# A change to a kernel

A Trainium2 kernel in raw Bass. Each change is traced through the code before it is run; then its result is given, and at the end why.

## The inputs

From the reference program:

~~~python
D_MODEL = 1024
BATCH = 1
SEQ = 128
DEPTH = 1
DEC_BATCH = 1
DEC_SEQ = 256
PAST_LEN = 128
GRID_W = 64
M_HEADS = 16
M_HEAD_DIM = 64
M_INNER = M_HEADS * M_HEAD_DIM
M_GROUPS = 2
M_STATE = 128
M_CONV = 5
M_CHUNK = 128
M_XBC = M_INNER + 2 * M_GROUPS * M_STATE
M_COLS = M_INNER + M_XBC + 2 * M_HEADS
R_HEADS = 16
R_HEAD_DIM = 64
R_INNER = R_HEADS * R_HEAD_DIM
R_DECAY_RANK = 64
R_ICLR_RANK = 64
R_GATE_RANK = 128
R_COLS = 3 * R_INNER + 2 * R_DECAY_RANK + 2 * R_ICLR_RANK + R_GATE_RANK
R_SPLITS = (R_INNER, 2 * R_INNER, 3 * R_INNER, 3 * R_INNER + 2 * R_DECAY_RANK,
            3 * R_INNER + 2 * R_DECAY_RANK + 2 * R_ICLR_RANK)
MIX_WIDTH = M_INNER + R_INNER
IN_COLS = M_COLS + R_COLS
E_GROUPS = 4
E_PER_GROUP = 8
N_EXPERTS = E_GROUPS * E_PER_GROUP
E_TOP_K = 2
D_EXPERT = 256
NORM_EPS = 1e-6
GN_EPS = 64e-5
kernel_name = "hybrid_ssd_rwkv7_hmoe_diffusion_step"
~~~

The reference program's inputs, by name, type and shape:

~~~text
x_prompt: float32 [1, 128, 1024]
x_sample: float32 [1, 256, 1024]
state_ssm_fwd: float32 [1, 1, 16, 64, 128]
state_ssm_bwd: float32 [1, 1, 16, 64, 128]
state_wkv_fwd: float32 [1, 1, 16, 64, 64]
state_wkv_bwd: float32 [1, 1, 16, 64, 64]
c: float32 [1, 1024]
c_ctx: float32 [1024]
w_ada: float32 [1, 1024, 6144]
b_ada: float32 [1, 6144]
norm1_w: float32 [1, 1024]
w_in: float32 [1, 1024, 6048]
m_conv_w: float32 [1, 5, 1536]
m_conv_b: float32 [1, 1536]
m_dt_bias: float32 [1, 2, 16]
m_a_log: float32 [1, 2, 16]
m_d_skip: float32 [1, 16]
m_norm_w: float32 [1, 1024]
r_mu: float32 [1, 3456]
r_w0: float32 [1, 2, 1024]
r_w_up: float32 [1, 2, 64, 1024]
r_a0: float32 [1, 2, 1024]
r_a_up: float32 [1, 2, 64, 1024]
r_g_up: float32 [1, 128, 1024]
r_k_k: float32 [1, 1024]
r_k_a: float32 [1, 1024]
r_r_k: float32 [1, 16, 64]
r_ln_w: float32 [1, 1024]
r_ln_b: float32 [1, 1024]
w_out: float32 [1, 2048, 1024]
norm2_w: float32 [1, 1024]
moe_w_grp: float32 [1, 1024, 4]
moe_b_grp: float32 [1, 4]
moe_w_exp: float32 [1, 1024, 32]
moe_b_exp: float32 [1, 32]
moe_w_gate: float32 [1, 32, 1024, 256]
moe_w_up: float32 [1, 32, 1024, 256]
moe_w_down: float32 [1, 32, 256, 1024]
final_norm_w: float32 [1024]
~~~

## The kernel

This version passes the check below. Parts that the changes do not touch are left out, as marked.

~~~python
from contextlib import ExitStack
import concourse.bass as bass
from concourse import mybir
ALU = mybir.AluOpType
ACT = mybir.ActivationFunctionType
AX = mybir.AxisListType
F32 = mybir.dt.float32
I32 = mybir.dt.int32
U32 = mybir.dt.uint32
ds = bass.ds
P = 128
D = 1024
KT = D // P
NTILE = 3
T = NTILE * P
GRID = 64
BLK = 512
# ... lines 18 to 21 left out
RT = 27
RING = 3
NEG_C = -0.6065306597126334
NE, EG, EPG, DE = 32, 4, 8, 256
CH = 64
NG = NE * CH // P
N_OVER = (2 * T - 1) // CH
N_OV = -(-N_OVER * CH // P)
N_GROUPS = NG + N_OV
N_CHUNKS = N_GROUPS * P // CH
V0 = dict(b_ada=0, norm1=48, conv_w=56, conv_b=116)
V1 = dict(mu=0, w0=27, a0=43, k_k=59, k_a=67, r_k=75, ln_w=83, ln_b=91, norm2=99, m_norm=107)
V1N = 115
ADA_N = [0, 1, 2, 3, 5, 7, 9, 10, 12, 13, 15, 16]
ADA_COLS = [0, 1, 2, 3, 6, 7, 8, 9, 4, 5, 10, 11]
X_N, Z_N, R = [4, 6, 8], [11, 14], 17
N_BLOCKS = R + 7
OFF = {1: ((0, 0), (1, 1)), 2: ((1, 0), (0, 1))}
class Chain:
    def __init__(self, eng, sem):
        self.eng, self.sem, self.n = eng, sem, 0
    def did(self, ins):
        ins.then_inc(self.sem, 1)
        self.n += 1
        return self.n
    def wait(self, n=None):
        self.eng.wait_ge(self.sem, self.n if n is None else n)
    def do(self, ins):
        self.did(ins)
        self.wait()
class LoopChain:
    def __init__(self, eng, sem, i, per):
        self.eng, self.sem, self.i, self.per, self.n = eng, sem, i, per, 0
    def did(self, ins):
        ins.then_inc(self.sem, 1)
        self.n += 1
        return self.n
    def wait(self, n=None):
        self.eng.wait_ge(self.sem, self.i * self.per + (self.n if n is None else n))
    def do(self, ins):
        self.did(ins)
        self.wait()
    def end(self):
        assert self.n == self.per, (self.n, self.per)
def program(nc, a, out):
    ctx = ExitStack()
    with ctx:
        def sb(name, shape, dt=F32):
            return ctx.enter_context(nc.sbuf_tensor(name, shape, dt))
        def sem(name):
            return ctx.enter_context(nc.semaphore(name))
        ps = ctx.enter_context(nc.psum_tensor("ps", [P, 8, 512], F32))
        ident = sb("ident", [P, P])
        ones = sb("ones", [P, P])
        bones = sb("bones", [P, P])
        tri = sb("tri", [P, 4, P])
        lvl = sb("lvl", [P, 5, 2, 32])
        i32 = sb("i32", [P, 32])
        merge = sb("merge", [P, 3, 320])
        sel32 = sb("sel32", [P, 32])
        par = sb("par", [P, 6])
        rst = sb("rst", [P, 2, T])
        vrows = sb("vrows", [P, 2, P])
        crows = sb("crows", [16, P])
        pv0 = sb("pv0", [P, P])
        pv1 = sb("pv1", [P, P])
        cond = sb("cond", [P, KT, 32])
        mod = sb("mod", [P, 32, 2])
        aff1 = sb("aff1", [P, KT, 2])
        aff2 = sb("aff2", [P, KT, 2])
        mum = sb("mum", [P, 7, RT])
        kam = sb("kam", [P, KT])
        drow = sb("drow", [P, 32 + 32 + 16])
        stat = sb("stat", [P, 16])
        dt = sb("dt", [P, NTILE, 32])
        dtmp = sb("dtmp", [P, NTILE, 32])
        dtl = sb("dtl", [P, NTILE, 32])
        dtr = sb("dtr", [P, NTILE, 32])
        la = sb("la", [P, NTILE, 32])
        ecs = sb("ecs", [P, 288])
        wdt = sb("wdt", [P, KT, 32])
        ring_a = sb("ring_a", [P, RING * KT * BLK])
        um_a = sb("um_a", [P, RT, T])
        mixm = sb("mixm", [P, KT, T])
# ... lines 106 to 111 stand in the diff
        btm = misc[:, 9216:9984].rearrange("p (j c) -> p j c", j=NTILE)
        bct = misc[:, 9984:11520].rearrange("p (i t) -> p i t", i=4)
        scratch = sb("scratch", [P, 2048 + 2 * BLK])
        raw = scratch[:, 0:784].rearrange("p (b t) -> p b t", b=2)
        acc = scratch[:, 784:1568].rearrange("p (b t) -> p b t", b=2)
        adas = scratch[:, 2048:3072].rearrange("p (b c) -> p b c", b=2)
        ring_s = [ring_a[:, 4096 * i:4096 * (i + 1)] for i in range(RING)]
        st_tiles = um_a[:, :, :].rearrange("p i t -> p (i t)")[:, 18 * T:18 * T + 2048]
        st_in = st_tiles.rearrange("p (d i n) -> p d i n", d=2, i=8)
        st_out = st_tiles.rearrange("p (d i n) -> p d i n", d=2, i=8)
        msc = ring_s[2][:, 0:1536].rearrange("p (d i q) -> p d i q", d=2, i=6)
        yoff = ring_s[2][:, 1536:2048]
        st0 = ring_s[2][:, 2048:4096].rearrange("p (d c) -> p d c", d=2)
        xdw = scratch[:, 0:2048].rearrange("p (b c) -> p b c", b=2)
        st1 = xdw
        xd = scratch[:, 2048:3072].rearrange("p (b d c) -> p b d c", b=2, d=2)
        wkv_ld = st_tiles[0:64, :].rearrange("p (d c) -> p d c", d=2)
        hT_flat = hT[:, :, :].rearrange("p k t -> p (k t)")
        lam = mixm[:, :, :].rearrange("p k t -> p (k t)").rearrange("p (b i s) -> p b i s", b=NTILE, i=8)
        seg = misc[:, 0:3072].rearrange("p (b i s) -> p b i s", b=NTILE, i=8)
        sq = misc[:, 11520:12032]
        mstat = sb("mstat", [P, 24])
        def at(flat, o, *shape):
            names = "abcd"[:len(shape)]
            n = 1
            for x in shape:
                n *= x
# ... lines 139 to 145 stand in the diff
        ax = [at(r, 2048, 2, 192) for r in ring_s]
        xcT = [at(r, 2432, 2, 2, 32) for r in ring_s]
        xc = [at(r, 2560, 2, 2, 32) for r in ring_s]
        yc = [at(r, 2688, 2, 2, 32) for r in ring_s]
        w6 = [at(r, 2816, 2, 64) for r in ring_s]
        x6 = [at(r, 2944, 2, 64) for r in ring_s]
        rhs_s = [at(r, 3584, 4, 64) for r in ring_s]
        us = [at(r, 3840, 2, 2, 64) for r in ring_s]
        mamba_w = [at(r, 3072, BLK) for r in ring_s]
        um_flat = um_a[:, :, :].rearrange("p i t -> p (i t)")
        half_mix = [at(um_flat, (8 * T, 16 * T)[r // 3] + BLK * (r % 3), BLK) for r in range(6)]
        sg = at(misc, 0, 2, T)
        am = at(misc, 768, 2, T)
        cs = at(misc, 1536, 2, T)
        csm = at(misc, 2304, 2, T)
        e_m = csm
        e_p = at(misc, 3072, 2, T)
        e_i = at(misc, 4608, 2, T)
        kd = at(misc, 5376, 2, T)
        be = at(misc, 6144, 2, NTILE, P)
        kap = at(misc, 6912, 2, NTILE, P)
        arrs = [at(misc, 7680, 2, NTILE, 2, P), at(scratch, 0, 2, NTILE, 2, P)]
        kk = at(misc, 9600, T)
        kroot = at(misc, 9984, T)
        rb = at(misc, 10368, T)
        eps_gn = sb("eps_gn", [P, 1])
        eps_rms = sb("eps_rms", [P, 1])
        tiny = sb("tiny", [P, 1])
        btks = [at(misc, 10752, 4, P), at(scratch, 1536, 4, P)]
        ktks = [at(misc, 11264, 4, P), at(scratch, 2048, 4, P)]
        vtks = [at(misc, 11776, NTILE, P), at(scratch, 2560, NTILE, P)]
        y_c = at(hT_flat, 0, T)
        yc0 = at(hT_flat, 384, T)
        ysq_c = at(hT_flat, 768, T)
        pair = sb("pair", [P, 1682])
        v_c = at(pair, 0, T)
        g_cs = [at(pair, 384, T), at(misc, 3840, T)]
        vbs = [at(pair, 768, T), at(misc, 4224, T)]
        tot = at(pair, 1152, 2, NTILE)
        e_halfs = [at(pair, 1158 + 6 * i, 2, NTILE) for i in range(2)]
        r0ps = [at(pair, 1170 + 256 * i, 2, 2, 64) for i in range(2)]
        stw = sb("stw", [P, 3, P])
        states = sb("states", [P, 8, 2, 64])
# ... lines 189 to 195 stand in the diff
        vec_t = sem("conditions_and_vectors_transposed")
        half_ps = sem("mamba_half_products")
        half_rd = sem("mamba_half_read")
        half_w = sem("mamba_half_weighed_and_added")
        vec_ready = sem("vectors_ready")
        cond_ready = sem("cond_ready")
        ada_ps = sem("ada_in_psum")
        ada_sb = sem("ada_copied")
        ada_cols = sem("ada_columns_in_psum")
        s_cond = sem("conditions_loaded")
        rstd = sem("roots_ready")
        xn_ready = sem("x_normalised")
        xT_ps = sem("x_transposed")
        hT_ready = sem("h_ready")
        proj = sem("projection_in_psum")
        proj_read = sem("projection_read")
        conv_acc = sem("conv_summed")
        conv_out = sem("conv_silu_done")
        conv_T = sem("conv_transposed")
        conv_tm = sem("conv_token_major")
        mix0 = sem("mix_started")
        dve_c = sem("dve_steps")
        dve_r = sem("dve_mix_steps")
        act_c = sem("act_steps")
        dt_ps = sem("dt_in_psum")
        out_done = sem("outputs_written")
        masks_ready = sem("inverse_constants_ready")
        dt_in = sem("softplus_input_ready")
        dt_ln = sem("softplus_log_ready")
        la_ready = sem("la_ready")
        cs_ps = sem("mamba_products_in_psum")
        cs_exp = sem("decay_factors_ready")
        score_ok = sem("scores_and_carried_states_ready")
        st_loaded = sem("ssm_states_loaded")
        st0_ok = sem("ssm_states_ready")
        xdw_ok = sem("weighted_x_ready")
        cst_ps = sem("chunk_states_in_psum")
        cst_out = sem("prompt_states_copied")
        lam_ok = sem("masked_la_ready")
        seg_ps = sem("segment_sums_in_psum")
        seg_exp = sem("segment_decays_ready")
        g_ok = sem("decayed_scores_ready")
        y_ps = sem("mamba_y_in_psum")
        y_sb = sem("mamba_y_read")
        off_ps = sem("state_y_in_psum")
        off_rd = sem("state_y_read")
        gated = sem("mamba_y_gated")
        ysq = sem("mamba_squares_and_roots")
        mroot = sem("mamba_roots_ready")
        ynorm = sem("mamba_y_normalised")
        ynorm_d = sem("mamba_y_last_half_normalised")
        yT_ps = sem("mamba_y_transposed")
        yT_sb = sem("mamba_mix_ready")
        act_m = sem("act_mamba_steps")
        dve_l = sem("dve_mamba_loop_steps")
        up_loaded = sem("up_projections_loaded")
        wkv_loaded = sem("wkv_states_loaded")
        wkv_T = sem("wkv_states_transposed")
        wkv_ok = sem("wkv_states_ready")
        wd_ok = sem("low_rank_activated")
        aux_ps = sem("aux_in_psum")
        aux_act = sem("aux_read_by_act")
        aux_dve = sem("aux_read_by_dve")
        ksq_ok = sem("k_squared")
        exp_in = sem("decay_sums_ready")
        exp_ok = sem("decays_ready")
        tot_ok = sem("tile_sums_ready")
        ehalf_ok = sem("half_decays_ready")
        v_ok = sem("v_copied")
        ab_ok = sem("alpha_beta_ready")
        rb_ok = sem("bonus_ready")
        i4_ok = sem("identities_ready")
        inv_ps = sem("inverse_products_in_psum")
        inv_sb = sem("inverse_products_ready")
        inv_j = sem("inverse_parts_joined")
        gram_ps = sem("grams_in_psum")
        gram_rd = sem("grams_masked")
        x_ok = sem("inverse_level_ready")
        xT_ok = sem("inverse_level_transposed")
        pool_k = sem("key_steps")
        yl_ps = sem("level_y_in_psum")
        yl_ok = sem("level_y_ready")
        zl_ps = sem("level_z_in_psum")
        r0_ok = sem("wkv_start_states_ready")
        rhs_ps = sem("rhs_in_psum")
        rhs_ok = sem("rhs_ready")
        u_ps = sem("u_in_psum")
        u_ok = sem("u_ready")
        yo_ps = sem("wkv_y_in_psum")
        yo_rd = sem("wkv_y_read")
        ws_ps = sem("wkv_state_in_psum")
        yc_ok = sem("wkv_y_ready")
        ysq_ok = sem("wkv_y_squared")
        kr_ok = sem("key_lengths_inverted")
        yr_ok = sem("wkv_deviations_inverted")
        pair_ok = sem("wkv_pair_done")
        fin_T = sem("wkv_final_transposed")
        fin_sb = sem("wkv_final_copied")
        dve_w = sem("dve_wkv_steps")
        dve_p = sem("dve_preparation_steps")
# ... lines 296 to 304 stand in the diff
            eng.wait_ge(w_in_slot[slot_of(n)], 16 * fills(n))
        def block_before(n):
            return max(i for i in range(n) if slot_of(i) == slot_of(n))
        def block_used(eng, n):
            if n in ADA_N:
                eng.wait_ge(ada_ps, ADA_N.index(n) + 1)
            elif n in X_N:
                eng.wait_ge(proj, 4 * (X_N.index(n) + 1))
            elif n in Z_N:
                eng.wait_ge(proj, XBC + 3 * (Z_N.index(n) + 1))
            else:
                eng.wait_ge(proj, XBC + 6 + 4 * (n - R) + 3)
        def ada_bank(i):
            return 4 + i % 2 if i < 4 else 7
        w_in_v = a["w_in"][0].rearrange("(k p) c -> p k c", p=P)
        w_ada_v = a["w_ada"][0].rearrange("(k p) c -> p k c", p=P)
        def block_source(n):
            if n in ADA_N:
                c = ADA_COLS[ADA_N.index(n)]
                return w_ada_v[:, :, BLK * c:BLK * (c + 1)]
            if n in X_N:
                c = D + BLK * X_N.index(n)
            elif n in Z_N:
                c = BLK * Z_N.index(n)
            else:
                c = RC + BLK * (n - R - 1 if n > R else 6)
                return w_in_v[:, :, c:min(c + BLK, RC + RT * P)]
            return w_in_v[:, :, c:c + BLK]
        QUADS = [(q, j) for q in range(2) for j in range(NTILE)]
        TILES = [24, 25, 26] + list(range(24))
        UNIT_AT = {5 + u: u for u in range(12)}
        OFF_AT = {11: (0, 1), 13: (0, 2), 16: (1, 1), 17: (1, 2)}
        def block_of(p):
            return (R, p) if p < 3 else (R + 1 + (p - 3) // 4, (p - 3) % 4)
        def unit(u):
            q, j = QUADS[u % 6]
            return u // 6, q, j
        def seg_banks(s):
            return 2 + 2 * ((s - 5) % 2)
        def off_banks(s):
            return seg_banks(s - 1)
        def y_place(u):
            return ps[:, 6 + u % 2, 0:256]
        TJ = ((1, 2), (0, 0), (2, 1))
        UNITS = ((0, 1), (1, 2), (0, 0), (1, 0))
        MEAN, VAR, KSQ, W_UP, A_UP, V_T, G_UP, BE_T, KAP_T, BONUS = 0, 1, 2, 3, 5, 7, 8, 9, 10, 11
        def aux_bank(c, n, width):
            return ps[:, 6 + n % 2 if c < 0 or (c == 7 and n >= KSQ) else 6, 0:width]
        def aux_free(pe, c, n):
            if n == MEAN:
                pe.wait_ge(aux_dve, c * 2 + 2)
            elif n == VAR:
                pe.wait_ge(aux_dve, c * 2 + 3)
            elif c < 0:
                if n > KSQ:
                    pe.wait_ge(aux_act, c * 10 + (10 + n - 2))
            elif c == 7 and n == KSQ + 1:
                pe.wait_ge(half_rd, 6)
            else:
                pe.wait_ge(aux_act, c * 10 + (10 + n - 1))
            return aux_bank(c, n, T)
        def keep_warm(pe, place, n):
            for _ in range(n):
                pe.matmul(place, ident[:, :], ident[:, :], start=True, stop=True)
        def warm_up(pe):
            def tiled(n, k, m, width):
                for i in range(n):
                    r, c = k * i % P, m * i % P
                    pe.matmul(ps[c:c + m, 3 * (i % 2), 0:width], ident[r:r + k, 0:m], ident[r:r + k, 0:width],
                              start=True, stop=True, tile_position=(r, c), skip_group_check=True)
            keep_warm(pe, ps[:, 3, 0:P], 16)
            tiled(16, 64, 64, 64)
            tiled(32, 32, 32, 32)
            tiled(12, 64, P, 64)
            tiled(12, P, 64, 64)
            tiled(12, P, P, 64)
        def aux_there(eng, c, n):
            eng.wait_ge(aux_ps, c * 12 + (12 + n + 1))
        def prep_pe(pe, c, n):
            o = aux_free(pe, c, n)
# ... lines 385 to 387 left out
            elif n < V_T:
# ... lines 389 to 391 left out
                pe.matmul(o, stw[64 * d:64 * d + 64, i, :], um_a[64 * d:64 * d + 64, 24 + i, :],
# ... lines 393 to 398 left out
            elif n == G_UP:
                pe.matmul(o, stw[:, 2, :], um_a[:, 26, :], start=True, stop=True).then_inc(aux_ps, 1)
# ... lines 401 to 496 left out
        def mamba_block(eng, n):
            i = n % RING
            eng.wait_ge(w_in_slot[i], 16 * (sum(slot_of(n) == i for n in range(N_BLOCKS)) + n // RING + 1))
        def mamba_out(pe, c, k):
# ... lines 501 to 506 left out
            pe.matmul(ps[:, 7, :], mixm[:, k, P * (r // 2):P * (r // 2) + P], mamba_w[n % RING],
                      start=(k == 0), stop=(k == KT - 1)).then_inc(half_ps, 1)
# ... lines 509 to 666 left out
        def exps_act(act, c, b, which=(0, 1, 2)):
# ... lines 668 to 746 left out
        def tile_of(i):
            return um_a[:, ds(i, 1), :].rearrange("p a t -> p (a t)")
# ... lines 749 to 910 left out
        um_f = um_a[:, :, :].rearrange("p i t -> p (i t)")
        xgT = at(um_f, 2048, 2, KT, P)
# ... lines 913 to 916 left out
        wr = at(pair, 0, KT, 36)
# ... lines 918 to 951 left out
        wgu = [[[(at(h, 0, 2, KT, DE), 0, KT)] for h in half],
# ... lines 953 to 958 left out
        def gate_up_source(name, e, k0, kn):
            return a[name][0, ds(e, 1)].rearrange("a (p k) f -> p (a k f)", k=KT)[:, DE * k0:DE * (k0 + kn)]
# ... lines 961 to 1003 left out
        wout_in = [wout0_in] + w_in_slot
        def wout_ready(eng, k):
            for i, (v, k0, n) in enumerate(WOUT):
                if k == k0 + n - 1 or k == k0:
                    eng.wait_ge(wout_in[i], 16 if i == 0 else 16 * (sum(slot_of(n) == i - 1 for n in range(N_BLOCKS)) + 16 + 1))
# ... lines 1009 to 1034 left out
        def rows_T(pe, n):
# ... lines 1036 to 1038 left out
            for k in range(KT):
# ... lines 1040 to 1043 left out
        def gate_up(pe, n, b, before=2):
# ... lines 1045 to 1047 left out
            for k in range(KT):
                for x in range(2):
                    h = slice(CH * x, CH * x + CH)
                    mm = pe.matmul(ps[h, 2 + b, :], xgT[:, b, k, h], gate_up_tile(b, x, k), start=(k == 0),
                                   stop=(k == KT - 1), tile_position=(0, CH * x), skip_group_check=True)
# ... lines 1053 to 1056 left out
                pe.wait_ge(ht_rd, m)
            for k in range(2):
                mm = pe.transpose(ps[:, 4, P * k:P * k + P], hid[:, b, P * k:P * k + P], ident[:, :])
            mm.then_inc(ht_ps, 1)
        def down_proj(pe, m, b):
            pe.wait_ge(ht_rd, m + 1)
            if late(m, 1):
                pe.wait_ge(yg_ok, m)
            for c in range(2):
                for k in range(2):
                    for x in range(2):
                        h = slice(CH * x, CH * x + CH)
                        mm = pe.matmul(ps[h, 5 + c, :], hidT[:, b, k, h], wdn[b][x][:, k, BLK * c:BLK * c + BLK],
                                       start=(k == 0), stop=(k == 1), tile_position=(0, CH * x), skip_group_check=True)
            mm.then_inc(dn_ps, 1)
        def select(dve, n):
            if late(n, 1):
                dve.tensor_scalar(srel, srel, float(P), None, ALU.subtract).then_inc(sel_c, 1)
            else:
                dve.tensor_copy(srel, slots).then_inc(sel_c, 1)
            dve.wait_ge(sel_c, n * 2 + 1)
            for j in range(NTILE):
                ins = dve.tensor_scalar(pick[:, j, :], irow, srel[:, 0, j:j + 1], None, ALU.is_equal)
            ins.then_inc(sel_c, 1)
            dve.wait_ge(sel_c, n * 2 + 2)
            for j in range(NTILE):
                ins = dve.scalar_tensor_tensor(pick[:, j, :], irow, srel[:, 1, j:j + 1], pick[:, j, :], ALU.is_equal, ALU.add)
            ins.then_inc(sel_ok, 1)
        def rows_copy(dve, n, b, before=2):
            dve.wait_ge(xt_ps, n + 1)
            if late(n, 2):
                dve.wait_ge(gu_ps, n - (before - 1))
            dve.tensor_copy(xgT[:, b, :, :].rearrange("p (g k) t -> p g (k t)", g=2), ps[:, 0:2, :]).then_inc(xt_rd, 1)
        def hidden_mul(dve, m, b, before=2):
            dve.wait_ge(silu_ok, m + 1)
            if late(m, 2):
                dve.wait_ge(ht_ps, m - (before - 1))
            dve.tensor_tensor(hid[:, b, :], hs[:, b, :], ps[:, 2 + b, DE:2 * DE], ALU.mult).then_inc(hid_ok, 1)
        def hidden_copy(dve, m, b, before=2):
            dve.wait_ge(ht_ps, m + 1)
            if late(m, 2):
                dve.wait_ge(dn_ps, m - (before - 1))
            dve.tensor_copy(hidT[:, b, :, :].rearrange("p k t -> p (k t)"), ps[:, 4, 0:256]).then_inc(ht_rd, 1)
        def silu_gate(act, n, b, before=2):
            act.wait_ge(gu_ps, n + 1)
            if late(n, 2):
                act.wait_ge(hid_ok, n - (before - 1))
            act.activation(hs[:, b, :], ps[:, 2 + b, 0:DE], ACT.Silu).then_inc(silu_ok, 1)
        def expert_out(act, m, b, stores=None):
            act.wait_ge(dn_ps, m + 1)
            if late(m, 2):
                act.wait_ge(yst[b], (m - b) * 8 if stores is None else stores * 16)
            act.activation(yg[:, b, :].rearrange("p (c n) -> p c n", c=2), ps[:, 5:7, :], ACT.Copy).then_inc(yg_ok, 1)
            act.wait_ge(yg_ok, m + 1)
            act.dma_start(y_dram[ds(m * P, P), :], yg[:, b, :]).then_inc(yst[b], 16)
        def overflow(eng):
            eng.wait_ge(meta_ok, 1)
            return eng.value_load(meta_i[0:1, 0:1], min_val=1, max_val=N_OV)
        small_loads = [(vrows[0:48, 0, :], a["b_ada"].rearrange("a (t p) -> (a t) p", p=P)),
                (vrows[48:56, 0, :], a["norm1_w"].rearrange("a (t p) -> (a t) p", p=P)),
                (vrows[56:116, 0, :], a["m_conv_w"].rearrange("a j (t p) -> (a j t) p", p=P)),
                (vrows[116:128, 0, :], a["m_conv_b"].rearrange("a (t p) -> (a t) p", p=P)),
                (vrows[0:27, 1, :], a["r_mu"].rearrange("a (t p) -> (a t) p", p=P)),
                (vrows[27:43, 1, :], a["r_w0"].rearrange("a d (t p) -> (a d t) p", p=P)),
                (vrows[43:59, 1, :], a["r_a0"].rearrange("a d (t p) -> (a d t) p", p=P)),
                (vrows[59:67, 1, :], a["r_k_k"].rearrange("a (t p) -> (a t) p", p=P)),
                (vrows[67:75, 1, :], a["r_k_a"].rearrange("a (t p) -> (a t) p", p=P)),
                (vrows[75:83, 1, :], a["r_r_k"].rearrange("a (t h) n -> (a t) (h n)", h=2)),
                (vrows[83:91, 1, :], a["r_ln_w"].rearrange("a (t p) -> (a t) p", p=P)),
                (vrows[91:99, 1, :], a["r_ln_b"].rearrange("a (t p) -> (a t) p", p=P)),
                (vrows[99:107, 1, :], a["norm2_w"].rearrange("a (t p) -> (a t) p", p=P)),
                (vrows[107:115, 1, :], a["m_norm_w"].rearrange("a (t p) -> (a t) p", p=P)),
                (drow[:, 0:32], a["m_dt_bias"].rearrange("a d h -> a (d h)").broadcast_to([P, 32])),
                (drow[:, 32:64], a["m_a_log"].rearrange("a d h -> a (d h)").broadcast_to([P, 32])),
                (drow[:, 64:80], a["m_d_skip"].broadcast_to([P, 16]))]
        block = ctx.enter_context(nc.Block())
        @block.sync
        def _(sp):
            sp.dma_start(crows[0:8, :], a["c_ctx"].rearrange("(t p) -> t p", p=P)).then_inc(s_cond, 16)
            sp.dma_start(crows[8:16, :], a["c"].rearrange("a (t p) -> (a t) p", p=P)).then_inc(s_cond, 16)
# ... lines 1137 to 1143 stand in the diff
                if n == 2:
                    sp.dma_start(xt[:, 0, :], a["x_prompt"][0]).then_inc(s_x, 16)
                    sp.dma_start(xt[:, 1:3, :], a["x_sample"][0].rearrange("(j p) c -> p j c", p=P)).then_inc(s_x, 16)
                if n == X_N[0]:
                    sp.dma_start(wdt[:, :, :], w_in_v[:, :, DTC:DTC + 32]).then_inc(s_wdt, 16)
                if n == R + 1:
                    for d, name in enumerate(("state_ssm_fwd", "state_ssm_bwd")):
                        sp.dma_start(st_in[:, d], a[name][0, 0].rearrange("(i h) p n -> (h p) i n", h=2)).then_inc(st_loaded, 16)
                    for i, w in enumerate(ups):
                        sp.dma_start(stw[:, i, :], w[:, 0:P]).then_inc(up_loaded, 16)
                if n == R + 2:
                    for d in range(2):
                        sp.wait_ge(cst_out, d + 1)
                        sp.dma_start(out[2 + d][0, 0].rearrange("(i h) p n -> (h p) i n", h=2), st_out[:, d]).then_inc(out_done, 16)
                if n == R + 3:
                    sp.wait_ge(out_done, 32)
                    for d, name in enumerate(("state_wkv_fwd", "state_wkv_bwd")):
                        sp.dma_start(wkv_ld[:, d, :].rearrange("v (h n) -> v h n", h=16),
                                     a[name][0, 0].rearrange("h v n -> v h n")).then_inc(wkv_loaded, 16)
            sp.wait_ge(rconst, 1)
            zsrc = zrow[0:16, :].unsqueeze(1)
            sp.dma_start(y_dram[NG * P:N_GROUPS * P, :].rearrange("(p r) (s c) -> p (r s) c", p=16, c=P),
                         zsrc.to_broadcast([16, (N_GROUPS - NG) * D // 16, P])).then_inc(zero_ok, 16)
            def mamba_weights(n):
                if n >= RING:
                    sp.wait_ge(half_ps, n - RING + 1)
                r, k = n // KT, n % KT
                sp.dma_start(mamba_w[n % RING], a["w_out"][0, P * k:P * k + P, BLK * (r % 2):BLK * (r % 2) + BLK]
                             ).then_inc(w_in_slot[n % RING], 16)
            sp.wait_ge(proj, XBC + 6 + RT)
            sp.wait_ge(off_ps, 8)
            sp.wait_ge(wkv_T, 1)
            sp.wait_ge(out_done, 32)
            for n in range(RING):
                mamba_weights(n)
            for c in range(7):
                for n in range(8 * c - 13, 8 * c - 5):
                    if n >= RING:
                        mamba_weights(n)
                sp.wait_ge(aux_ps, c * 12 + 9)
                for i, w in enumerate(ups):
                    sp.dma_start(stw[:, i, :], w[:, c * P + P:c * P + 2 * P]).then_inc(up_loaded, 16)
            for n in range(6 * KT - 5, 6 * KT):
                mamba_weights(n)
            sp.wait_ge(half_ps, 6 * KT)
            sp.wait_ge(v_ok, 8)
            sp.wait_ge(ab_ok, 16)
            sp.wait_ge(aux_ps, 7 * 12 + 9)
            for i, (v, k, n) in enumerate(WOUT):
                if i == 3:
                    sp.wait_ge(yo_rd, 27)
                sp.dma_start(v, a["w_out"][0, D + P * k:D + P * (k + n)].rearrange("(k p) c -> p k c", p=P)).then_inc(wout_in[i], 16)
            sp.dma_start(brt[:, 0:4], a["moe_b_grp"].broadcast_to([P, 4])).then_inc(late_in, 16)
            sp.dma_start(brt[:, 4:36], a["moe_b_exp"].broadcast_to([P, 32])).then_inc(late_in, 16)
            sp.dma_start(wr[:, :, 0:4], a["moe_w_grp"][0].rearrange("(k p) c -> p k c", p=P)).then_inc(late_in, 16)
            sp.dma_start(wr[:, :, 4:36], a["moe_w_exp"][0].rearrange("(k p) c -> p k c", p=P)).then_inc(late_in, 16)
            x_row = [(x1[:, 0, :], a["x_prompt"][0]),
                     (x1[:, 1:3, :], a["x_sample"][0].rearrange("(j p) c -> p j c", p=P))]
            for dst, src in x_row:
                sp.dma_start(dst, src).then_inc(x_again, 16)
            sp.wait_ge(fin_sb, 2)
            for d in range(2):
                sp.dma_start(out[4 + d][0, 0].rearrange("h v n -> v h n"),
                             wkv_in[:, d, :].rearrange("v (h n) -> v h n", h=16)).then_inc(out_done, 16)
            sp.wait_ge(out_done, 16 * 4)
            sp.wait_ge(out_ps, 3)
            sp.wait_ge(late_in, 16 * 4)
            sp.dma_start(fnw, a["final_norm_w"].rearrange("(a c) -> a c", a=1).broadcast_to([P, D])).then_inc(late_in, 16)
            def gate_up_piece(b, x, piece, e):
                v, k0, kn = wgu[b][x][piece]
                for i, name in enumerate(("moe_w_gate", "moe_w_up")):
                    sp.dma_start(v[:, i].rearrange("p k f -> p (k f)"), gate_up_source(name, e, k0, kn)
                                 ).then_inc(gu_in[b], 16)
            def down_weights(b, x, e):
                sp.dma_start(wdn[b][x], a["moe_w_down"][0, e:e + 1].rearrange("a (k p) c -> p (a k) c", p=P)
                             ).then_inc(dn_in[b], 16)
            for x in range(2):
                gate_up_piece(0, x, 0, x)
            for x in range(2):
                down_weights(0, x, x)
# ... lines 1224 to 1248 left out
        def _(pool):
# ... lines 1250 to 1256 left out
            pool.memset(lvl_w, 0.0)
# ... lines 1258 to 1268 left out
            for l in range(5):
                b = 1 << l
                for up in range(2):
                    v = lvl_w[:, l, up, :].rearrange("p (n h b) -> p n h b", h=2, b=b)[:, :, up, :]
# ... lines 1273 to 1278 left out
            for q in range(4):
                r = slice(32 * q, 32 * q + 32)
                pool.tensor_copy(lvl[r, :, :, :].rearrange("p l u c -> p (l u) c"),
                                 lvl_w[r, :, :, r].rearrange("p l u c -> p (l u) c"))
# ... lines 1283 to 1307 left out
            pool.tensor_copy(v_c, um_a[:, 16, :]).then_inc(v_ok, 1)
            pool.wait_ge(off_ps, 8)
            pool.wait_ge(gated, 6)
            def keys(p):
                pool.wait_ge(aux_act, p * 10 + (A_UP + 1))
                k, r = um_a[:, p + 8, :], um_a[:, p, :]
# ... lines 1314 to 1328 left out
            slots_m = ring_a[:, :].rearrange("p (s x) -> p s x", s=RING)[:, :, 1536:2048].rearrange(
# ... lines 1330 to 1341 left out
            for c in range(7):
# ... lines 1343 to 1345 left out
                pool.tensor_copy(v_c, um_a[:, c + 17, :]).then_inc(v_ok, 1)
# ... lines 1347 to 1367 left out
        def _(pe):
# ... lines 1369 to 1404 left out
            for k in range(KT):
# ... lines 1406 to 1410 left out
            def project(n, c, t):
                for k in range(KT):
                    mm = pe.matmul(ps[:, t % 4 if isinstance(t, int) else t, 0:T],
                                   slot(n)[:, k, P * c:P * c + P], hT[:, k, :],
                                   start=(k == 0), stop=(k == KT - 1))
# ... lines 1416 to 1428 left out
            pe.wait_ge(hT_ready, KT)
# ... lines 1430 to 1445 left out
            for i in range(6):
# ... lines 1447 to 1450 left out
                for k in range(KT):
                    mm = pe.matmul(ps[:, i % 4, :], hT[:, k, P * j:P * j + P], slot(n)[:, k, :],
                                   start=(k == 0), stop=(k == KT - 1))
# ... lines 1454 to 1462 left out
            for j in range(NTILE):
                for k in range(KT):
                    mm = pe.matmul(ps[:, 7, 32 * j:32 * j + 32], hT[:, k, P * j:P * j + P], wdt[:, k, :],
                                   start=(k == 0), stop=(k == KT - 1))
# ... lines 1467 to 1488 left out
            def chunk_states(job):
# ... lines 1490 to 1501 left out
                else:
                    for grp in range(2):
                        mm = pe.matmul(ps[:, b + grp, :], btm[:, j, P * grp:P * grp + P],
                                       xdw[:, job % 2, BLK * grp:BLK * grp + BLK], start=True, stop=True)
# ... lines 1506 to 1536 left out
            def state_y(s):
                grp, j = OFF_AT[s]
                pe.wait_ge(seg_exp, UNIT_AT[s - 1] + 1)
                for i, (d, src) in enumerate(OFF[j]):
                    pe.matmul(ps[:, off_banks(s) + i, :], bct[:, 2 + grp, P * j:P * j + P],
                              (st0, st1)[src][:, d, BLK * grp:BLK * grp + BLK], start=True, stop=True).then_inc(off_ps, 1)
# ... lines 1543 to 1610 left out
            for k, j in steps:
# ... lines 1612 to 1617 left out
                for c in range(2):
                    mm = pe.matmul(ps[:, 2 * j + c, :], um_a[:, k, P * j:P * j + P], wout_tile(k)[:, BLK * c:BLK * c + BLK],
                                   start=(k == 0), stop=(k == KT - 1))
                if k == KT - 1:
                    mm.then_inc(out_ps, 1)
            pe.wait_ge(gate_ok, 4)
            def x1_T(j):
                pe.wait_ge(xn2_ok, j + 1)
                for k in range(KT):
                    mm = pe.transpose(ps[:, 2 * j + k // 4, P * (k % 4):P * (k % 4) + P], h2[:, j, P * k:P * k + P], ident[:, :])
                mm.then_inc(h2T_ps, 1)
            def logits(j):
                pe.wait_ge(h2T_ok, j + 1)
                pe.wait_ge(h2T_act, j + 1)
                for k in range(KT):
                    mm = pe.matmul(ps[:, 7, 128 + 36 * j:164 + 36 * j], hT[:, k, P * j:P * j + P], wr[:, k, :],
                                   start=(k == 0), stop=(k == KT - 1))
                return mm
            def h2_back(j):
                for k in range(KT):
# ... lines 1638 to 1692 left out
        def _(act):
# ... lines 1694 to 1737 left out
            for i in range(6):
                act.wait_ge(proj, XBC + i + 1)
                n, j = i // 3, i % 3
                ins = act.activation(zs[:, j, BLK * n:BLK * n + BLK], ps[:, i % 4, :], ACT.Silu)
# ... lines 1742 to 1753 left out
            def mix_start(p):
# ... lines 1755 to 1758 left out
                act.activation(um_a[:, t, :], ps[:, p % 2, 0:T], ACT.Copy, scale=mum[:, 0, t:t + 1]).then_inc(mix0, 1)
# ... lines 1760 to 1778 left out
            def norm(n):
                grp, j = n // 3, n % 3
                act.wait_ge(gated, n + 1)
                xv = xs[:, j, BLK * grp:BLK * grp + BLK]
                act.activation(sq[:, :], xv, ACT.Square, accum_out=mstat[:, n:n + 1]).then_inc(ysq, 1)
                act.wait_ge(ysq, 2 * n + 1)
                act.activation(mstat[:, 6 + n:7 + n], mstat[:, n:n + 1], ACT.Ln, scale=1.0 / BLK,
# ... lines 1786 to 1796 left out
            def low_rank():
                act.wait_ge(proj_read, XBC + 6 + 3)
                act.activation(um_a[:, 24, :], um_a[:, 24, :], ACT.Tanh)
                act.activation(um_a[:, 26, :], um_a[:, 26, :], ACT.Sigmoid).then_inc(wd_ok, 1)
# ... lines 1801 to 1868 left out
            def h2_half(j):
                act.wait_ge(h2T_ps, j + 1)
                for k in range(4, KT):
# ... lines 1872 to 1880 left out
            for j in range(NTILE):
                act.wait_ge(h2_ps, j + 1)
                act.activation(h2[:, j, :].rearrange("p (k b q) -> p b q k", k=KT, b=2),
                               ps[:, 2 * j:2 * j + 2, :].rearrange("p b (q k) -> p b q k", k=KT), ACT.Copy).then_inc(h2_ok, 1)
# ... lines 1885 to 1918 left out
        def _(dve):
# ... lines 1920 to 1950 left out
            for k in range(KT):
# ... lines 1952 to 2011 left out
            def mix(p):
                t = TILES[p]
                dve.wait_ge(mix0, p + 1)
                u, o = ps[:, p % 2, 0:T], um_a[:, t, :]
# ... lines 2016 to 2061 left out
            def decayed_scores(u):
# ... lines 2063 to 2065 left out
                h, c = 8 * grp + 4 * q, BLK * grp + 256 * q
# ... lines 2067 to 2075 left out
            def y_add(u):
                grp, q, j = unit(u)
                dve.wait_ge(y_ps, u + 1)
                h, c = 64 + 8 * grp + 4 * q, BLK * grp + 256 * q
# ... lines 2080 to 2083 left out
            def gate(grp, j):
                dve.wait_ge(y_sb, 6 * grp + 3 + j + 1)
                xv = xs[:, j, BLK * grp:BLK * grp + BLK]
                dve.tensor_tensor(xv, xv, zs[:, j, BLK * grp:BLK * grp + BLK], ALU.mult).then_inc(gated, 1)
            def state_y_add(s):
                grp, j = OFF_AT[s]
                dve.wait_ge(y_sb, 6 * grp + 3 + j + 1)
                for i, (d, _) in enumerate(OFF[j]):
# ... lines 2092 to 2097 left out
                    xv = xs[:, j, BLK * grp:BLK * grp + BLK]
# ... lines 2099 to 2166 left out
            for r in range(6):
                j, c = r // 2, slice(BLK * (r % 2), BLK * (r % 2) + BLK)
                dve.tensor_tensor(half_mix[r], half_mix[r], g1[:, min(j, 1), c], ALU.mult).then_inc(half_w, 1)
            for r in range(6):
                j, c = r // 2, slice(BLK * (r % 2), BLK * (r % 2) + BLK)
# ... lines 2172 to 2317 left out
~~~

## The check

Each version is built for the chip and then run in the instruction-level simulator with its race detector on. The run must end, and the outputs must be finite and agree with the reference within bounds. A version can fail by a data race, a semaphore race, a deadlock, NaN or inf, wrong values, a read of memory that it has not written, or a refusal by the build. The simulator fills memory that was never written with NaN and refuses most reads of bytes that still belong to an earlier tile.

## Change 1, to the kernel above

~~~diff
--- before.py
+++ after.py
@@ -106,6 +106,7 @@
         hT = sb("hT", [P, KT, T])
         misc = sb("misc", [P, 12288])
         ring = ring_a[:, :].rearrange("p (s k c) -> p s k c", s=RING, k=KT)
+        spare = um_a[:, :, :].rearrange("p i t -> p (i t)")[:, 0:KT * BLK].rearrange("p (k c) -> p k c", k=KT)
         xt = misc[:, 0:3072].rearrange("p (j c) -> p j c", j=NTILE)
         zs = misc[:, 3072:6144].rearrange("p (j c) -> p j c", j=NTILE)
         xs = misc[:, 6144:9216].rearrange("p (j c) -> p j c", j=NTILE)
@@ -139,7 +140,7 @@
             v = flat[:, o:o + n]
             return v if len(shape) == 1 else v.rearrange(
                 f"p ({' '.join(names)}) -> p {' '.join(names)}", **dict(zip(names, shape)))
-        lvl_w = at(um_a[:, :, :].rearrange("p i t -> p (i t)"), 0, 5, 2, P)
+        lvl_w = at(um_a[:, :, :].rearrange("p i t -> p (i t)"), 12 * T, 5, 2, P)
         gb = [at(r, 0, 2, 2, P) for r in ring_s]
         gk = [at(r, 512, 2, 2, 2, P) for r in ring_s]
         xT = [at(r, 1536, 2, 2, P) for r in ring_s]
@@ -189,7 +190,7 @@
         wkv_in = scratch[0:64, 0:2048].rearrange("p (d c) -> p d c", d=2)
         s_small = sem("small_loads")
         s_x = sem("x_loaded")
-        w_in_slot = [sem(f"block_in_slot_{i}") for i in range(RING)]
+        w_in_slot = [sem(f"block_in_slot_{i}") for i in range(RING + 1)]
         s_wdt = sem("wdt_loaded")
         pool_c = sem("pool_steps")
         const_ready = sem("constants_ready")
@@ -296,9 +297,9 @@
         dve_q = sem("dve_group_norm_steps")
         idle = sem("idle")
         def slot_of(n):
-            return n % RING if n < R else (n - R) % 2
+            return n % (RING + 1) if n < R else 1 - (n - R) % 2
         def slot(n):
-            return ring[:, slot_of(n)]
+            return ring[:, slot_of(n)] if slot_of(n) < RING else spare
         def fills(n):
             return sum(slot_of(i) == slot_of(n) for i in range(n + 1))
         def block_ready(eng, n):
@@ -1137,7 +1138,7 @@
             ups = [a["r_w_up"][0].rearrange("d r c -> (d r) c"), a["r_a_up"][0].rearrange("d r c -> (d r) c"),
                    a["r_g_up"][0]]
             for n in range(N_BLOCKS):
-                if n >= RING:
+                if n > RING:
                     block_used(sp, block_before(n))
                 src = block_source(n)
                 sp.dma_start(slot(n)[:, :, 0:src.shape[2]], src).then_inc(w_in_slot[slot_of(n)], 16)
~~~

### Trace

1. Hunks in order.
 - `spare` is a new view of floats 0..4096 per partition of `um_a` (tiles 0 to 10.67 at T=384).
 - `lvl_w` moves from float 0 to 12*384=4608, ending at 5888.
 - `w_in_slot` grows from 3 to 4 semaphores.
 - `slot_of` becomes n%4 below 17, and 1-(n-17)%2 from 17 on. `slot` returns `spare` for slot 3.
 - The load loop guard becomes `n > RING`.

2. Shapes. `um_a` is 27*384=10368 floats, so 4096 fits. `spare` is [P, 8, 512], the same shape as `ring[:, i]`. `slot(n)[:, k, P*c:P*c+P]` and `slot(n)[:, :, 0:src.shape[2]]` index it alike. No SBUF is added. One more semaphore joins roughly 110 printed names, and the Trainium skill gives 256 per core.

3. Slot table by hand. Slot 0: 0,4,8,12,16,18,20,22. Slot 1: 1,5,9,13,17,19,21,23. Slot 2: 2,6,10,14. Slot 3: 3,7,11,15. `block_before(4)`=0, the first call, so `max` has an element. `block_before(17)`=13 and `block_before(18)`=16.

4. Is every overwrite guarded? Blocks 0..3 go to four fresh places. n=4 waits ada_ps>=1, n=7 waits ada_ps>=4 (block 3), n=8 waits proj>=4 (block 4). n=11 waits ada_ps>=6 (block 7), and n=15 waits proj>=XBC+3 (block 11, the first Z). n=17 waits ada_ps>=10 (13), n=18 waits ada_ps>=12 (16), and n=19 waits proj>=XBC+6+3 (17). n=23 waits on block 21. Each names the last reader of its slot.

5. Could the SP queue stall for ever? Every `block_used` wait names an earlier block. The old layout made 17 wait on 15 and 18 on 16, so PE already consumed 15 before needing 17, and 16 before 18. Now 17 waits on 13 only, and 18 still on 16. The other reuse distances are four where they were three, or unchanged at two. No new cycle is visible.

6. Counts. `block_ready` waits 16*fills(n): block 15 needs 64 on slot 3, and block 23 needs 16*8=128 on slot 1. A refill is issued only after PE used the previous fill, for which PE had waited on the full count. No two loads of one slot are therefore in flight on its semaphore.

7. Semaphore reuse later. `mamba_block` and `wout_ready` recompute `sum(slot_of(n) == i ...)`: now 8, 8, 4 for slots 0..2. Mamba piece 0 waits 16*(8+0+1)=144, piece 47 waits 16*(4+15+1)=320 on slot 2. `wout_ready` at i=3 waits 16*(4+16+1)=336. These equal the increments. The outer `n` in `n // RING` is not the generator's own. `wout_in` gains a fifth entry, while WOUT could index at most four before.

8. `um_a` against `spare`. Is block 15 read before tile 0 is overwritten? `TILES` starts 24, 25, 26, beyond `spare`. Tile 0 comes at p=3, from block 18 by `block_of(3)`. Its load waits ada_ps>=12, while block 15 is ada index 10, count 11. The skill's PSUM page has matmuls completing in program order, so block 15's reads precede the block 18 projection. `mix_start` writes from that projection's PSUM output. Blocks 3, 7 and 11 are earlier still.

9. Block 3 loads with no wait at all. The printed early writer of that region was Pool's `pool.memset(lvl_w, 0.0)`. It now covers 4608..5888, above 4096. `st_tiles` begins at 6912, so it meets neither. `half_mix` at 8T is a late use, after projection.

10. Does moved `lvl_w` meet a mix write? It spans tiles 12..15, written from p=15 on, later than tile 0, whose write had to follow the Pool copies in the old layout. Pool's copies into `lvl` use the view by name, so they follow the move.

11. Ring scratch. Slot 2 still ends with block 14, so `msc`, `yoff` and `st0` see the same last reader. Slots 0 and 1 swap parity at the end: block 23 is now in slot 1. SP's mamba loads wait `proj, XBC + 6 + RT`, all projections. Pool's writes through `slots_m` have left-out guards, but that view covers all three slots, and one of 0 and 1 always held block 23. A writer of slot 1 alone after block 22 is not printed.

12. No fault was found. The riskiest access is the unguarded and repeated loading of `spare` inside `um_a`. It is closed by `lvl_w` at 12*T and by `block_used(sp, block_before(18))`, which puts block 15's read before tile 0's write. Remaining doubt lies in left-out early uses of `um_a` or slot 1. The forecast is a pass.

Verdict before the run: it passes the check (chance of passing: 86 in 100).

### Result

The version passed the check. It also gave the right result on a Trainium2 chip.

## Why change 1 passed

A near version failed with a data race:

~~~text
RaceCondition: Single-core race (core 0)
WRITE(um_a) without proper synchronization with prior op WRITE(um_a) which is Pool instruction #11, but this WRITE is only synchronized with Pool instructions through #4. The current op is SDMA packets on HWDGE queue of SP (qSPDynamicHW) engines 0,1,2,3,4,5,6,7,8,9,10,11,12,13,14,15 (#7 on engine 0).
Prior Instruction I-519 :  PL Memset out=[dt.float32@um_a_set:[[10368, 128], [1, 1280]]] mode=Const constant=0 
[cut]
~~~

From that version to this one:

~~~diff
--- before.py
+++ after.py
@@ -141,5 +141,5 @@
             return v if len(shape) == 1 else v.rearrange(
                 f"p ({' '.join(names)}) -> p {' '.join(names)}", **dict(zip(names, shape)))
-        lvl_w = at(um_a[:, :, :].rearrange("p i t -> p (i t)"), 0, 5, 2, P)
+        lvl_w = at(um_a[:, :, :].rearrange("p i t -> p (i t)"), 12 * T, 5, 2, P)
         gb = [at(r, 0, 2, 2, P) for r in ring_s]
         gk = [at(r, 512, 2, 2, 2, P) for r in ring_s]
~~~

The change loads weight blocks into `spare`, floats 0 to 4096 of each `um_a` row. Block 3 is the first to go there. Under `if n > RING:` it is issued with no `block_used` wait, so only disjoint addresses can protect it from earlier users of `um_a`.

The printed early writer is Pool's `pool.memset(lvl_w, 0.0)`. With `lvl_w` at `12 * T` = 4608, its 1280 floats end at 5888: above `spare`, and below `st_tiles` at 6912.

The near version kept `lvl_w` at 0, inside `spare`. Its message names a Pool Memset of `[1, 1280]` on `um_a`, which is 5 × 2 × 128. It says that an SP DMA write is synchronised with Pool only through #4, not #11. That DMA is likely block 3's load; the cut message does not name its source. The one differing line removes the overlap.

Later reuse is ordered by the code. The loads of blocks 7, 11 and 15 wait for the reader of the previous block in slot 3. The load of block 18 waits `ada_ps` >= 12, past block 15's count of 11, before tile 0 is projected and written. The deciding rule, that a DMA and a Pool write to the same bytes need an ordering, comes from the message.

The trace in hindsight. The forecast was right. Step 9 decided it: an unguarded block 3 load, kept apart from the Pool memset by 4096 against 4608. Step 8 closed the other end with counts 11 and 12. The recounts agree: slot totals 8, 8, 4 and 4, waits of 64, 128, 144, 320 and 336, and tile 12 at p=15.



Steps 9 and 10 rest partly on left-out lines: other early users of `um_a`, and what orders Pool's copies out of `lvl_w` before the mix writes of tiles 12 to 15. Step 11 rests on left-out guards around `slots_m` and slot 1. The passing run found no race in any of them. The chip run gave the right result but is no proof of ordering.

To carry over. When a prefetch gains an extra slot laid over an existing buffer and its first load has no wait, compare its address range with every early writer of that buffer, setup scratch on another engine included. Then check that the slot's last read precedes the buffer's next use.
